# A change to a kernel

A Trainium2 kernel in raw Bass. Each change is traced through the code before it is run; then its result is given, and at the end why.

## The inputs

From the reference program:

~~~python
D_MODEL = 1024
BATCH = 1
SEQ = 512
DEPTH = 1
HEAD_DIM = 64
NSA_HEADS = 8
NSA_KV = 2
NSA_REP = NSA_HEADS // NSA_KV
RWKV_HEADS = 8
NSA_WIDTH = NSA_HEADS * HEAD_DIM
RWKV_WIDTH = RWKV_HEADS * HEAD_DIM
MIX_WIDTH = NSA_WIDTH + RWKV_WIDTH
KV_WIDTH = NSA_KV * HEAD_DIM
ROPE_DIM = HEAD_DIM // 4
ROPE_THETA = 500000.0
CMP_BLOCK = 32
CMP_STRIDE = 16
CMP_HIDDEN = 256
SEL_BLOCK = 64
SEL_TOPK = 8
WINDOW = 512
Q_BLOCK = 128
DECAY_RANK = 64
ICLR_RANK = 64
RWKV_SHIFT_WIDTH = 3 * RWKV_WIDTH + DECAY_RANK + ICLR_RANK
IN_SIZES = (NSA_WIDTH, KV_WIDTH, KV_WIDTH, KV_WIDTH, KV_WIDTH, KV_WIDTH, KV_WIDTH,
            3 * NSA_HEADS, NSA_WIDTH, RWKV_SHIFT_WIDTH, RWKV_WIDTH)
IN_WIDTH = sum(IN_SIZES)
SCALE = HEAD_DIM ** -0.5
RMS_EPS = 1e-6
GN_EPS = 64e-5
NEG_INF = -1e30
FORCE_BONUS = 1e3
DEPTH_2 = 2
CHUNK = 64
N_MIXERS = 2
MEM_LEN = 256
MEM_WIDTH = D_MODEL // 4
MEM_HEADS = 4
MEM_HEAD_DIM = MEM_WIDTH // MEM_HEADS
TOKEN_WIDTH = D_MODEL - MEM_WIDTH
GLA_HEADS = 4
def setup_inputs(seed=0):
    out = dict(first_inputs(seed))
    for name, value in second_inputs(seed + 1).items():
        if name != "x":
            out[name + "_2"] = value
    return out
def setup_inputs(seed=0):
    import zlib
    import numpy as np
    out = dict(_drawn_inputs(seed))
    spreads = {}
    factors = {'cmp_pos_k': 8.0,
     'decay_up': 8.0,
     'k_k': 3.784,
     'gn_b': 2.672,
     'mem_norm_2': 8.0,
     'gla_gate_b_2': 3.416,
     'gla_out_norm_2': 13.524,
     'mem_qk_norm_2': 8.0,
     'conv_b_2': 2.84}
    for name, (base, spread) in spreads.items():
        noise = np.random.default_rng([zlib.crc32(name.encode()), seed]).standard_normal(out[name].shape)
        drawn = base * np.exp(spread * noise) if base else spread * noise
        out[name] = __import__('jax').numpy.asarray(drawn.astype(out[name].dtype))
    for name, factor in factors.items():
        out[name] = (out[name] * factor).astype(out[name].dtype)
    return out
~~~

## The kernel

This version passes the check below. Parts that the changes do not touch are left out, as marked.

~~~python
import math
from contextlib import ExitStack
from dataclasses import dataclass
import numpy as np
import concourse.bass as bass
from concourse import mybir
F32 = mybir.dt.float32
F32R = mybir.dt.float32r
ACT = mybir.ActivationFunctionType
ALU = mybir.AluOpType
AX = mybir.AxisListType
P = 128
# ... lines 13 to 27 left out
CH = 64
NCH = T // CH
# ... lines 30 to 34 left out
GH, GK, GV = 4, 96, 192
# ... lines 36 to 81 left out
    for what in plan:
# ... lines 83 to 87 left out
    for what in plan:
# ... lines 89 to 132 left out
def product(nc, acc, left, right, first, last):
    nc.tensor.matmul(acc, lhsT=left[0], rhs=right[0], start=first, stop=False)
    nc.tensor.matmul(acc, lhsT=left[0], rhs=right[1], start=False, stop=False)
    return nc.tensor.matmul(acc, lhsT=left[1], rhs=right[0], start=False, stop=last)
class Gained:
# ... lines 138 to 153 left out
    def scalar(self, act):
# ... lines 155 to 157 left out
        for j in range(KD):
# ... lines 159 to 162 left out
            nc.scalar.activation(self.hi[:, j, :], self.x[:, j, :], ACT.Copy, scale=self.gain[:, j:j + 1]
# ... lines 164 to 174 left out
        if self.col is not None:
            act.wait_ge(self.s_ct, self.cols + 1)
            nc.scalar.activation(self.col[:, :], self.col_bank, ACT.Copy).then_inc(self.s_col, 1)
# ... lines 178 to 307 left out
        mm = product(self.nc, self.banks[half][b][:, :], self.ring.outputs(self.n0 + pos, kk % 2, b), self.src(self.order[kk]),
                     kk == 0, kk == KD - 1)
# ... lines 310 to 388 left out
class FeedForward:
# ... lines 390 to 492 left out
    def scalar(self, act):
# ... lines 494 to 496 left out
        for j in range(FT):
# ... lines 498 to 512 left out
            nc.scalar.activation(self.m_hi[:, j, :], self.m[:, :], ACT.Copy).then_inc(self.s_mh, 1)
# ... lines 514 to 536 left out
class LayerOneMemory:
    def __init__(self, nc, c):
# ... lines 539 to 547 left out
        self.kv = at("k", r + 2048 * RT_WA, "kv", [P, 4, NCH, CH])
# ... lines 549 to 562 left out
        self.en, self.vtok = at("f", x + 8192, "en", [P, 4, T]), at("n", x + 8192, "vtok", [P, 4, NCH, CH])
        s = Shelf(nc, "l1c", x + 16384)
        self.amx, self.ars, self.g_end = s.sb("amx", [P, 64]), s.sb("ars", [P, 64]), s.sb("gend", [P, 4, NCH])
        self.last = at("s", s.at, "last", [P, CH])
        self.mean, self.var = s.sb("mean", [P, 32]), s.sb("var", [P, 32])
        self.abk = at("b", b, "abk", [P, 4, 4, NCH, CH])
        self.w1 = at("n", b + 16384, "w1", [P, CMP_B // 2, CMP_H])
        s = Shelf(nc, "l1a", a)
        self.av = at("a", a, "av", [P, 4, NCH, CH])
# ... lines 572 to 574 left out
        self.mb = at("a", s.at, "mb", [P, 2, NCH, CH])
        self.s, self.s1, self.tmp = s.sb("s", [P, 2, 4, CH]), s.sb("s1", [P, 4, CH]), s.sb("tmp", [P, 4, CH])
        self.gt, self.gates = s.sb("gt", [24, T]), s.sb("gates", [P, TT, 24])
        self.mask_add, self.mask = s.sb("maskadd", [P, TT, 32]), s.sb("mask", [P, TT, 32])
# ... lines 579 to 582 left out
        self.g = at("g", s.at, "g", [P, 2, NCH, CH])
# ... lines 584 to 587 left out
        self.z, self.y = at("z", a + 36864, "z", [P, 4, NCH, CH]), at("y", a + 36864, "y", [P, 4, NCH, CH])
    def kr(self, rows, i, cs):
        return self.rt[rows, i:i + 5:4, cs]
class Sparse:
# ... lines 592 to 601 left out
    def __init__(self, nc, k, m, banks, hi, lo, projected, values):
# ... lines 603 to 608 left out
        (self.s_sw, self.s_t1, self.s_t2, self.s_rot, self.s_gs, self.s_gt, self.s_gate, self.s_xp, self.s_h, self.s_plain, self.s_ht, self.s_hid,
         self.s_kv, self.s_kc, self.s_zero, self.s_cs, self.s_d, self.s_mx, self.s_e, self.s_n, self.s_tr, self.s_pt, self.s_co,
         self.s_o) = sems(nc, "nsa", "sw", "t1", "t2", "rot", "gs", "gt", "gate", "xp", "h", "plain", "ht", "hid", "kv", "kc", "zero", "cs",
# ... lines 612 to 616 left out
    def begin(self, sp):
# ... lines 618 to 624 left out
        for kv, t0 in ((0, CT_KC), (1, CT_VC)):
            sp.dma_start(m.other[0:64, kv, :], m.ct[64:128, t0, :]).then_inc(self.i_other[kv], 16)
            sp.dma_start(m.other[64:128, kv, :], m.ct[0:64, t0, :]).then_inc(self.i_other[kv], 16)
# ... lines 628 to 633 left out
        sp.dma_start(m.mask[:, :, :], k["cmp_mask"]).then_inc(self.i_mm, 16)
    def load(self, sp, kv, i):
        c = slice(4 * i, 4 * i + 4)
        sp.dma_start(self.m.w1[:, c, :], self.k["w1v" if kv else "w1k"][:, c, :]).then_inc(self.i_w1[i], 16)
    def sync(self, sp):
        for what, n, i in self.order:
# ... lines 640 to 645 left out
        for what, n, i in self.order:
# ... lines 647 to 662 left out
        for what, n, i in self.order:
# ... lines 664 to 743 left out
    def hidden(self, pe, kv, i):
        m = self.m
        if i == 0:
            pe.wait_ge(self.s_xp, 4 * kv + 4)
        pe.wait_ge(self.i_w1[i], 16 * kv + 16)
        for j in range(4 * i, 4 * i + 4):
            mm = self.nc.tensor.matmul(self.b[kv][0:2 * CMP_N, 0:CMP_H], lhsT=m.xp[:, kv, :, :, j].rearrange("p g c -> p (g c)"),
# ... lines 751 to 786 left out
    def scalar(self, act):
        nc, m, b, N = self.nc, self.m, self.b, 64
        for what, n, i in self.order:
# ... lines 790 to 793 left out
            if what == "plain":
                act.wait_ge(self.s_h, 4 * n + 4)
                nc.scalar.activation(m.plain[:, n, :], b[n][0:2 * CMP_N, 0:CMP_H], ACT.Copy).then_inc(self.s_plain, 1)
# ... lines 797 to 803 left out
            if what == "unit":
                u = n - 2
                if 0 <= u < N:
# ... lines 807 to 810 left out
                    nc.scalar.activation(m.apt[:, u % 2, 0:w], b[2][:, 0:w], ACT.Copy).then_inc(self.s_apt, 1)
# ... lines 812 to 818 left out
            if what == "turn":
                act.wait_ge(self.s_tr, n + 1)
                nc.scalar.activation(m.pt[:, 4 * n:4 * n + 4, :], self.b[2 + n][:, :].rearrange("p (h q) -> p h q", h=4), ACT.Copy
                                     ).then_inc(self.s_pt, 1)
            if what == "mix":
# ... lines 824 to 826 left out
                nc.scalar.activation(self.hi[:, n, :], m.ct[:, CT_GN + n, :], ACT.Copy).then_inc(self.s_mhi, 1)
            yield
    def vector(self, dve):
        for what, n, i in self.order:
# ... lines 831 to 849 left out
            if what == "scores":
                self.masked(dve, n)
# ... lines 852 to 884 left out
    def inputs(self, dve, kv):
        m = self.m
        if kv == 0:
            dve.wait_ge(self.i_pos, 16)
            dve.wait_ge(self.s_rot, 2)
        for cross in range(2):
            if cross:
                dve.wait_ge(self.i_other[kv], 32)
            for half, rows in enumerate(HALVES):
                g = 1 - half if cross else half
                src = m.other[rows, kv, :] if cross else m.ct[rows, CT_KC + kv, :]
                ap = bass.AP(tensor=src.tensor, offset=src.offset + half, ap=[src.ap[0], [CMP_S, CMP_N], [2, CMP_B // 2]])
                self.nc.vector.tensor_tensor(
                    m.xp[rows, kv, g, :, :], ap, m.pos[rows, kv, :].unsqueeze(1).broadcast_to([64, CMP_N, CMP_B // 2]),
                    ALU.add).then_inc(self.s_xp, 1)
    def masked(self, dve, half):
        nc, m, C = self.nc, self.m, CMP_N
        if half == 0:
            dve.wait_ge(self.i_ma, 16)
            dve.wait_ge(self.i_mm, 16)
        dve.wait_ge(self.s_cs, 1)
        c = slice(16 * half, 16 * half + 16)
        s3 = m.sc[:, c, 0:C]
        nc.vector.tensor_tensor(s3.rearrange("p (h t) c -> p h t c", h=4),
                                self.b[half][:, :].rearrange("p (h t c) -> p h t c", h=4, t=TT)[:, :, :, 0:C],
                                m.mask_add[:, :, 0:C].unsqueeze(1).broadcast_to([P, 4, TT, C]), ALU.add).then_inc(self.s_d, 1)
        dve.wait_ge(self.s_d, 2 * half + 1)
        nc.vector.tensor_reduce(m.mx[:, c], s3, AX.X, ALU.max).then_inc(self.s_mx, 1)
        dve.wait_ge(self.s_mx, half + 1)
        nc.vector.tensor_tensor(s3, s3, m.mx[:, c].unsqueeze(2).broadcast_to([P, 16, C]), ALU.subtract).then_inc(self.s_d, 1)
    def softmax(self, dve):
# ... lines 916 to 921 left out
        nc.vector.tensor_tensor(s4, s4, m.mask[:, :, 0:C].unsqueeze(1).broadcast_to([P, 8, TT, C]), ALU.mult
# ... lines 923 to 956 left out
class Recurrent:
# ... lines 958 to 966 left out
    for n in range(26):
        order += [("level", n, 0)] + [("merge", n - 1, 0)] * (5 <= n <= 24)
    order += [("pre", n, 0) for n in range(8)] + [("gain", i, 0) for i in range(4)]
    for c in range(NCH):
        order += [("as", c, 0), ("u", c, 0), ("ds", c, 0), ("y", c, 0)]
    tail = len(order)
    order += [("mean", 0, 0), ("var", 0, 0)]
    last = len(order)
    order += [("out", i, 0) for i in range(4)]
    n = len(order)
    mixed = [RT_WA] + [RT_K + i for i in range(4)] + [RT_R + i for i in range(4)] + [RT_V + i for i in range(4)]
    levels = 6
    def __init__(self, nc, k, m, col, banks, hi, lo, sparse, s_in, projected):
        self.nc, self.k, self.m, self.col, self.b, self.hi, self.lo, self.sparse = nc, k, m, col, banks, hi, lo, sparse
        self.s_in, self.projected = s_in, projected
        self.i_lora, self.i_w0, self.i_ds, self.i_sm, self.i_la = sems(nc, "rf", "ilora", "iw0", "ids", "ism", "ila")
        (self.s_d, self.s_mix, self.s_th, self.s_w, self.s_sw, self.s_a, self.s_aa, self.s_sq, self.s_ss, self.s_max, self.s_ln,
         self.s_en, self.s_key, self.s_rk, self.s_g, self.s_eg, self.s_bs, self.s_fin) = sems(
            nc, "rf", "d", "mix", "th", "w", "sw", "a", "aa", "sq", "ss", "max", "ln", "en", "key", "rk", "g", "eg",
            "bs", "fin")
        (self.s_t, self.s_tc, self.s_p, self.s_pc, self.s_mb, self.s_lg, self.s_gc, self.s_dd, self.s_z, self.s_wv,
         self.s_dz) = sems(nc, "rc", "t", "tc", "p", "pc", "mb", "g", "gc", "dd", "z", "w", "dz")
        (self.s_pre, self.s_prec, self.s_as, self.s_rhs, self.s_pu, self.s_u, self.s_ds, self.s_s1, self.s_tmp, self.s_st,
         self.s_y, self.s_yc) = sems(nc, "rs", "pre", "prec", "as", "rhs", "pu", "u", "ds", "s1", "tmp", "st", "y", "yc")
        (self.s_sg, self.s_gb, self.s_gw, self.s_mean, self.s_cen, self.s_q, self.s_var, self.s_l, self.s_r, self.s_sc, self.s_ot,
         self.s_yn, self.s_m, self.s_mhi, self.s_mlo) = sems(nc, "ro", "sg", "gb", "gw", "mean", "cen", "q", "var", "l", "r",
                                                             "sc", "t", "yn", "m", "mhi", "mlo")
    def begin(self, sp):
        m, k = self.m, self.k
        sp.dma_start(m.lora[:, :], k["lora"]).then_inc(self.i_lora, 16)
        sp.dma_start(m.w0[:, :], k["w0"]).then_inc(self.i_w0, 16)
        sp.dma_start(m.dsum[:, :], k["decay_sum"]).then_inc(self.i_ds, 16)
    def sync(self, sp):
        for what, n, i in self.order:
            if what == "turn" and n == 0:
                sp.wait_ge(self.s_a, 4)
                sp.wait_ge(self.s_w, 4)
                sp.dma_start(self.m.small[:, :, :], self.k["small"]).then_inc(self.i_sm, 16)
                sp.dma_start(self.m.last[:, :], self.k["last"]).then_inc(self.i_la, 16)
            yield
# ... lines 1007 to 1012 stand in the diff
                                             ALU.subtract).then_inc(self.s_mlo, 1)
            yield
    def tensor(self, pe):
        nc, m, k, b = self.nc, self.m, self.k, self.b
        wa = m.rt[:, RT_WA, :]
        for what, n, i in self.order:
            if what == "decays":
                if n == 0:
                    pe.wait_ge(self.i_lora, 16)
                    pe.wait_ge(self.i_w0, 16)
                    pe.wait_ge(self.s_th, 1)
                if n >= 2:
                    pe.wait_ge(self.s_sw, n - 1)
                nc.tensor.matmul(b[n % 2][:, :], lhsT=wa[0:64, n * P:n * P + P], rhs=m.lora[0:64, :], start=True, stop=False)
                nc.tensor.matmul(b[n % 2][:, :], lhsT=k["ones"][0:1, :], rhs=m.w0[:, :], start=False, stop=True
                                 ).then_inc(self.s_w, 1)
            if what == "rates":
                if n >= 2:
                    pe.wait_ge(self.s_aa, n - 1)
                nc.tensor.matmul(b[2 + n % 2][:, :], lhsT=m.lora[64:128, n * P:n * P + P], rhs=wa[64:128, :],
                                 start=True, stop=True).then_inc(self.s_a, 1)
            if what == "squares":
                pe.wait_ge(self.s_sq, n + 1)
                if n < 2:
                    pe.wait_ge(self.s_sw, 4)
                else:
                    pe.wait_ge(self.s_max, n - 1)
                nc.tensor.matmul(b[n % 2][:, :], lhsT=k["heads"][:, :], rhs=m.eg[:, n, :], start=True, stop=True
                                 ).then_inc(self.s_ss, 1)
            if what == "decay":
                if n == 0:
                    pe.wait_ge(self.i_ds, 16)
                    pe.wait_ge(self.s_aa, 4)
                if n >= 2:
                    pe.wait_ge(self.s_eg, 2 * n - 2)
                for t in range(TT):
                    mm = nc.tensor.matmul(b[2 + n % 2][:, t * P:t * P + P], lhsT=m.sw[:, t, n * P:n * P + P], rhs=m.dsum[:, :],
                                          start=True, stop=True)
                mm.then_inc(self.s_g, 1)
# ... lines 1052 to 1062 left out
            if what == "level":
                if n < 4 * self.levels:
# ... lines 1065 to 1069 left out
            if what == "as":
                pe.wait_ge(self.s_st, n + 1)
# ... lines 1072 to 1085 left out
            if what == "ds":
                pe.wait_ge(self.s_u, n + 1)
                if n:
                    pe.wait_ge(self.s_tmp, n)
# ... lines 1090 to 1094 left out
            if what == "y":
                if n:
                    pe.wait_ge(self.s_yc, n)
                for j in range(4):
                    out = slice(CH * j, CH * j + CH)
                    for rows in HALVES:
                        nc.tensor.matmul(b[3][rows, out], lhsT=m.abk[rows, 3, j, n, :], rhs=m.vtok[rows, j, n, :],
                                         start=True, stop=False)
                    for rows in HALVES:
                        nc.tensor.matmul(b[3][rows, out], lhsT=m.abk[rows, 1, j, n, :], rhs=m.u[rows, n % 2, j, :],
                                         start=False, stop=False)
                    for rows in HALVES:
                        mm = nc.tensor.matmul(b[3][rows, out], lhsT=m.rt[rows, RT_R + j, n * CH:n * CH + CH],
                                              rhs=m.s[rows, n % 2, j, :], start=False, stop=True)
                mm.then_inc(self.s_y, 1)
            if what == "out":
                pe.wait_ge(self.s_sc, n + 1)
                for c in range(NCH):
                    for rows in HALVES:
                        mm = nc.tensor.matmul(b[n][rows, CH * c:CH * c + CH], lhsT=m.y[rows, n, c, :],
                                              rhs=k["ident"][rows, rows], start=True, stop=True)
                mm.then_inc(self.s_ot, 1)
            yield
    def turn(self, pe, n):
        m, i = self.m, n % 4
        src = m.rt[:, (RT_V, RT_B, RT_K)[n // 4] + i, :]
        if n == 0:
            pe.wait_ge(self.s_fin, 4)
        if n >= 2:
            pe.wait_ge(self.s_tc, n - 1)
        for c in range(NCH):
            for rows in HALVES:
                mm = self.nc.tensor.matmul(self.b[n % 2][rows, CH * c:CH * c + CH], lhsT=src[rows, c * CH:c * CH + CH],
                                           rhs=self.k["ident"][rows, rows], start=True, stop=True)
        mm.then_inc(self.s_t, 1)
    def pair(self, pe, n):
        m = self.m
        which, i, c0 = n // 8, n // 2 % 4, 4 * (n % 2)
        src = m.rt[:, (RT_B if which == 0 else RT_K) + i, :]
        if n >= 2:
            pe.wait_ge(self.s_pc, n - 1)
        for c in range(4):
            cs = slice((c0 + c) * CH, (c0 + c + 1) * CH)
            for rows in HALVES:
                mm = self.nc.tensor.matmul(
                    self.b[2 + n % 2][rows, 2 * CH * c:2 * CH * c + 2 * CH].rearrange("p (a t) -> p a t", a=2),
                    lhsT=src[rows, cs], rhs=m.kr(rows, i, cs), start=True, stop=True)
# ... lines 1142 to 1165 stand in the diff
                                               rhs=m.g[rows, n % 2, c, :], start=True, stop=True)
            mm.then_inc(self.s_dz, 1)
        pe.wait_ge(self.s_wv, n)
        for c in range(NCH):
            for rows in HALVES:
                mm = self.nc.tensor.matmul(self.b[3][rows, CH * c:CH * c + CH], lhsT=m.g[rows, n % 2, c, :],
                                           rhs=m.w[rows, i, c, :], start=True, stop=True)
        mm.then_inc(self.s_dd, 1)
    def pre(self, pe, n):
        m, which, i = self.m, n // 4, n % 4
        if n == 0:
            pe.wait_ge(self.s_wv, 24)
        if n >= 2:
            pe.wait_ge(self.s_prec, n - 1)
        for c in range(NCH):
            for rows in HALVES:
                left = m.abk[rows, 2, i, c, :] if which == 0 else m.ktok[rows, i, c, :]
                mm = self.nc.tensor.matmul(self.b[n % 2][rows, CH * c:CH * c + CH], lhsT=left, rhs=m.vtok[rows, i, c, :],
                                           start=True, stop=True)
        mm.then_inc(self.s_pre, 1)
    def scalar(self, act):
        nc, m, b, col = self.nc, self.m, self.b, self.col
        for what, n, i in self.order:
            if what == "low":
                act.wait_ge(self.s_mix, 1)
                nc.scalar.activation(m.rt[0:64, RT_WA, :], m.rt[0:64, RT_WA, :], ACT.Tanh).then_inc(self.s_th, 1)
            if what == "decays":
                act.wait_ge(self.s_w, n + 1)
                nc.scalar.activation(m.sw[:, n, :], b[n % 2][:, :], ACT.Sigmoid).then_inc(self.s_sw, 1)
            if what == "rates":
                act.wait_ge(self.s_a, n + 1)
                nc.scalar.activation(m.aa[:, n, :], b[2 + n % 2][:, :], ACT.Sigmoid, bias=col["a0"][:, n:n + 1]
                                     ).then_inc(self.s_aa, 1)
            if what == "squares":
                act.wait_ge(self.s_mix, n + 2)
                nc.scalar.activation(m.eg[:, n, :], m.rt[:, RT_K + n, :], ACT.Square, scale=col["k_k"][:, n:n + 1]
                                     ).then_inc(self.s_sq, 1)
            if what == "root":
                act.wait_ge(self.s_max, 4)
                nc.scalar.activation(m.eg[:, :, :], m.eg[:, :, :], ACT.Ln, scale=2.0 ** 32).then_inc(self.s_ln, 1)
                act.wait_ge(self.s_ln, 1)
                nc.scalar.activation(m.en[:, :, :], m.eg[:, :, :], ACT.Exp, scale=-0.5, bias=self.k["eps"][:, 2:3]
                                     ).then_inc(self.s_en, 1)
            if what == "decay":
                act.wait_ge(self.s_g, n + 1)
                act.wait_ge(self.s_rk, n + 1)
                nc.scalar.activation(m.eg[:, n, :], b[2 + n % 2][:, :], ACT.Exp).then_inc(self.s_eg, 1)
                nc.scalar.activation(m.en[:, n, :], b[2 + n % 2][:, :], ACT.Exp, scale=-1.0).then_inc(self.s_eg, 1)
            if what == "turn":
                out = (m.vtok, m.btok, m.ktok)[n // 4]
                if n == 0:
                    act.wait_ge(self.s_fin, 4)
                act.wait_ge(self.s_t, n + 1)
                nc.scalar.activation(out[:, n % 4, :, :], b[n % 2][:, :].rearrange("p (c t) -> p c t", t=CH), ACT.Copy
                                     ).then_inc(self.s_tc, 1)
            if what == "level" and n < 4 * self.levels:
# ... lines 1222 to 1228 stand in the diff
                if n >= 2:
                    act.wait_ge(self.s_y, n - 1)
                nc.scalar.activation(m.u[:, n % 2, :, :], b[1][:, 0:4 * CH].rearrange("p (i t) -> p i t", t=CH), ACT.Copy
                                     ).then_inc(self.s_u, 1)
            if what == "gate":
                act.wait_ge(*self.projected)
                nc.scalar.activation(m.ct[:, CT_G:CT_G + 4, :], m.ct[:, CT_G:CT_G + 4, :], ACT.Silu).then_inc(self.s_sg, 1)
            if what == "gain":
                act.wait_ge(self.s_gb, n + 1)
                nc.scalar.activation(m.ct[:, CT_G + n, :], m.ct[:, CT_G + n, :], ACT.Copy, scale=col["gn_w"][:, n:n + 1]
                                     ).then_inc(self.s_gw, 1)
            if what == "y":
                act.wait_ge(self.s_y, n + 1)
                nc.scalar.activation(m.y[:, :, n, :], b[3][:, 0:4 * CH].rearrange("p (i t) -> p i t", t=CH), ACT.Copy
                                     ).then_inc(self.s_yc, 1)
                if n >= 2:
                    self.square(act, n - 2)
            if what == "mean":
                self.square(act, NCH - 2)
                self.square(act, NCH - 1)
            if what == "var":
                act.wait_ge(self.s_var, NCH)
                nc.scalar.activation(m.var[:, :], m.var[:, :], ACT.Ln, scale=1.0 / HD, bias=self.k["eps"][:, 1:2]
                                     ).then_inc(self.s_l, 1)
                act.wait_ge(self.s_l, 1)
                nc.scalar.activation(m.var[:, :], m.var[:, :], ACT.Exp, scale=-0.5).then_inc(self.s_r, 1)
            if what == "out":
                act.wait_ge(self.s_m, n + 1)
                nc.scalar.activation(self.hi[:, 4 + n, :], m.ct[:, CT_G + n, :], ACT.Copy).then_inc(self.s_mhi, 1)
            yield
    def square(self, act, c):
        m = self.m
        act.wait_ge(self.s_cen, c + 1)
        if c >= 2:
            act.wait_ge(self.s_var, c - 1)
        self.nc.scalar.activation(m.ysq[:, c % 2, :, :], m.y[:, :, c, :], ACT.Square).then_inc(self.s_q, 1)
    def shift(self, dve, n):
        nc, m, j = self.nc, self.m, self.mixed[n]
        p, d = m.rt[:, j, :], m.mixd[:, n % 2, :]
        if n >= 2:
            dve.wait_ge(self.s_mix, n - 1)
        dve.wait_ge(self.s_in, n + 1)
        nc.vector.tensor_tensor(d[:, 1:T], p[:, 0:T - 1], p[:, 1:T], ALU.subtract)
        nc.vector.tensor_scalar(d[:, 0:1], p[:, 0:1], -1.0, None, ALU.mult).then_inc(self.s_d, 1)
        dve.wait_ge(self.s_d, n + 1)
        nc.vector.scalar_tensor_tensor(out=p, in0=d, scalar=self.col["mu"][:, j - RT_R:j - RT_R + 1], in1=p, op0=ALU.mult, op1=ALU.add
                                       ).then_inc(self.s_mix, 1)
    def vector(self, dve):
        nc, m, b = self.nc, self.m, self.b
        for what, n, i in self.order:
            if what == "low":
                self.shift(dve, 0)
            if what == "decays":
                self.shift(dve, 1 + n)
            if what == "rates":
                self.shift(dve, 5 + n)
            if what == "squares":
                self.shift(dve, 9 + n)
                dve.wait_ge(self.s_ss, n + 1)
                nc.vector.tensor_scalar(m.eg[:, n, :], b[n % 2][:, :], 1e-24, None, ALU.max).then_inc(self.s_max, 1)
            if what == "key":
                self.key(dve, n)
            if what == "decay":
                self.decay(dve, n)
            if what == "pair":
                which, j, c0 = n // 8, n // 2 % 4, 4 * (n % 2)
                if n == 0:
                    dve.wait_ge(self.i_sm, 16)
                    dve.wait_ge(self.i_la, 16)
                    dve.wait_ge(*self.projected)
                if n == 8:
                    dve.wait_ge(self.sparse.s_h, 8)
                dve.wait_ge(self.s_p, n + 1)
                dst = m.abk[:, 2 * which:2 * which + 2, j, c0:c0 + 4, :].rearrange("p a c t -> p c a t")
                nc.vector.tensor_tensor(dst, b[2 + n % 2][:, :].rearrange("p (c a t) -> p c a t", c=4, a=2),
                                        m.small[:, 0:2, :].unsqueeze(1).broadcast_to([P, 4, 2, CH]), ALU.mult
                                        ).then_inc(self.s_pc, 1)
# ... lines 1306 to 1316 stand in the diff
                if n == 0:
                    dve.wait_ge(self.sparse.s_co, 4)
                dve.wait_ge(self.s_pre, n + 1)
                nc.vector.tensor_copy((m.av if n < 4 else m.kv)[:, n % 4, :, :],
                                      b[n % 2][:, :].rearrange("p (c t) -> p c t", t=CH)).then_inc(self.s_prec, 1)
                if n == 7:
# ... lines 1323 to 1330 stand in the diff
            if what == "ds" and n < NCH - 1:
                dve.wait_ge(self.s_s1, n + 1)
                dve.wait_ge(self.s_ds, n + 1)
                nc.vector.tensor_tensor(m.tmp[:, :, :], b[2][:, 0:4 * CH].rearrange("p (i t) -> p i t", t=CH), m.s1[:, :, :],
                                        ALU.add).then_inc(self.s_tmp, 1)
# ... lines 1336 to 1341 stand in the diff
                if n == 0:
                    dve.wait_ge(self.s_sg, 1)
                g = m.bonus[:, n, :]
                nc.vector.scalar_tensor_tensor(out=g, in0=g, scalar=self.col["gn_b"][:, n:n + 1], in1=m.ct[:, CT_G + n, :],
                                               op0=ALU.add, op1=ALU.mult).then_inc(self.s_gb, 1)
            if what == "y":
                if n >= 1:
                    self.centre(dve, n - 1)
                if n >= 3:
                    self.variance(dve, n - 3)
            if what == "mean":
                self.centre(dve, NCH - 1)
                for c in (NCH - 3, NCH - 2):
                    self.variance(dve, c)
            if what == "var":
                self.variance(dve, NCH - 1)
            if what == "out":
                yn, g = m.yn[:, n, :], m.ct[:, CT_G + n, :]
                if n == 0:
                    dve.wait_ge(self.s_r, 1)
                    self.scale(dve, 0)
                if n < 3:
                    self.scale(dve, n + 1)
                dve.wait_ge(self.s_ot, n + 1)
                dve.wait_ge(self.s_gw, 4)
                nc.vector.tensor_tensor(yn, b[n][:, :], g, ALU.mult).then_inc(self.s_yn, 1)
                dve.wait_ge(self.s_yn, n + 1)
                nc.vector.tensor_tensor(g, yn, m.bonus[:, n, :], ALU.add).then_inc(self.s_m, 1)
            yield
    def centre(self, dve, c):
        nc, m = self.nc, self.m
        y, mean = m.y[:, :, c, :], m.mean[:, 4 * c:4 * c + 4]
        dve.wait_ge(self.s_yc, c + 1)
        nc.vector.tensor_reduce(mean, y, AX.X, ALU.add).then_inc(self.s_mean, 1)
        dve.wait_ge(self.s_mean, c + 1)
        nc.vector.scalar_tensor_tensor(out=y, in0=mean.unsqueeze(2).broadcast_to([P, 4, CH]), scalar=-1.0 / HD, in1=y,
                                       op0=ALU.mult, op1=ALU.add).then_inc(self.s_cen, 1)
    def variance(self, dve, c):
        dve.wait_ge(self.s_q, c + 1)
        self.nc.vector.tensor_reduce(self.m.var[:, 4 * c:4 * c + 4], self.m.ysq[:, c % 2, :, :], AX.X, ALU.add
                                     ).then_inc(self.s_var, 1)
    def scale(self, dve, i):
        y = self.m.y[:, i, :, :]
        self.nc.vector.tensor_tensor(y, y, self.m.var[:, i:i + 29:4].unsqueeze(2).broadcast_to([P, NCH, CH]), ALU.mult
                                     ).then_inc(self.s_sc, 1)
    def key(self, dve, j):
        nc, m, col = self.nc, self.m, self.col
        r, kk, key = m.rt[:, RT_R + j, :], m.rt[:, RT_KK + j, :], m.rt[:, RT_K + j, :]
        tmp = m.mixd[:, j % 2, :]
        if j == 0:
            dve.wait_ge(self.s_mix, 13)
            dve.wait_ge(self.s_en, 1)
            dve.wait_ge(self.s_aa, 4)
        nc.vector.scalar_tensor_tensor(out=kk, in0=key, scalar=col["k_k"][:, j:j + 1], in1=m.en[:, j, :], op0=ALU.mult,
                                       op1=ALU.mult).then_inc(self.s_key, 1)
        nc.vector.tensor_scalar(tmp, m.aa[:, j, :], -1.0, col["k_a"][:, j:j + 1], ALU.add, ALU.mult).then_inc(self.s_key, 1)
        dve.wait_ge(self.s_key, 4 * j + 2)
        nc.vector.scalar_tensor_tensor(out=key, in0=tmp, scalar=1.0, in1=key, op0=ALU.add, op1=ALU.mult).then_inc(self.s_key, 1)
        dve.wait_ge(self.s_key, 4 * j + 3)
        nc.vector.scalar_tensor_tensor(out=m.bonus[:, j, :], in0=r, scalar=col["r_k"][:, j:j + 1], in1=key, op0=ALU.mult,
                                       op1=ALU.mult).then_inc(self.s_rk, 1)
        nc.vector.tensor_tensor(m.aa[:, j, :], m.aa[:, j, :], kk, ALU.mult).then_inc(self.s_key, 1)
    def decay(self, dve, j):
        nc, m = self.nc, self.m
        r, key, v = (m.rt[:, t + j, :] for t in (RT_R, RT_K, RT_V))
        eg, en = m.eg[:, j, :], m.en[:, j, :]
        dve.wait_ge(self.s_eg, 2 * j + 2)
        dve.wait_ge(self.s_key, 4 * j + 4)
        dve.wait_ge(self.s_rk, j + 1)
        nc.vector.tensor_tensor(r, r, eg, ALU.mult)
        nc.vector.tensor_tensor(key, key, en, ALU.mult)
        nc.vector.tensor_tensor(m.aa[:, j, :], m.aa[:, j, :], en, ALU.mult)
        k3 = m.rt[:, RT_KK + j, :].rearrange("p (c t) -> p c t", t=CH)
        g3 = eg.rearrange("p (c t) -> p c t", t=CH)
        nc.vector.scalar_tensor_tensor(out=k3[:, :, 1:CH], in0=k3[:, :, 1:CH], scalar=-1.0, in1=g3[:, :, 0:CH - 1],
                                       op0=ALU.mult, op1=ALU.mult)
        nc.vector.tensor_scalar(k3[:, :, 0], k3[:, :, 0], -1.0, None, ALU.mult)
        nc.vector.tensor_copy(m.g_end[:, j, :], g3[:, :, CH - 1])
        dve.wait_ge(self.s_bs, j + 1)
        nc.vector.tensor_tensor(m.bonus[:, j, :], self.b[j % 2][:, :], v, ALU.mult).then_inc(self.s_fin, 1)
# ... lines 1422 to 1442 stand in the diff
            nc.vector.tensor_tensor(m.z[:, i, :, :], self.b[2][:, :].rearrange("p (c t) -> p c t", t=CH), m.z[:, i, :, :], ALU.add
                                    ).then_inc(self.s_z, 1)
        dve.wait_ge(self.s_dd, n - 3)
        nc.vector.tensor_tensor(m.w[:, i, :, :], self.b[3][:, :].rearrange("p (c t) -> p c t", t=CH), m.w[:, i, :, :], ALU.add
                                ).then_inc(self.s_wv, 1)
class MemoryNorm:
    n = 3
    def __init__(self, nc, tag, k, mem_gain, mem, m_hi, m_lo, sqm, m_rstd, m_col, m_bank, col_bank, k_gain, gain, s_in):
        self.nc, self.k, self.mem_gain = nc, k, mem_gain
        self.mem, self.hi, self.lo, self.sqm = mem, m_hi, m_lo, sqm
        self.m_rstd, self.m_col = m_rstd, m_col
        self.m_bank, self.col_bank = m_bank, col_bank
        self.k_gain, self.gain, self.s_in = k_gain, gain, s_in
        (self.i_mem, self.s_hi, self.s_lo, self.s_msq, self.s_mss, self.s_ln, self.s_r, self.s_ct, self.s_col,
         self.s_g) = sems(nc, tag, "imem", "hi", "lo", "msq", "mss", "ln", "r", "ct", "col", "g")
    def pair(self, j):
        return self.hi[:, j, :], self.lo[:, j, :]
    def ready(self, pe, j):
        pe.wait_ge(self.s_lo, j + 1)
    def begin(self, sp):
        sp.dma_start(self.mem[:, :, :], self.k["mem"]).then_inc(self.i_mem, 16)
    def sync(self, sp):
        return
        yield
    def split(self, act):
        for j in range(KD):
            self.nc.scalar.activation(self.hi[:, j, :], self.mem[:, j, :], ACT.Copy, scale=self.mem_gain[:, j:j + 1]
                                      ).then_inc(self.s_hi, 1)
    def scalar(self, act):
        nc = self.nc
        act.wait_ge(self.i_mem, 16)
        self.split(act)
        for j in range(4):
            nc.scalar.activation(self.sqm[:, j, :], self.mem[:, j, :], ACT.Square).then_inc(self.s_msq, 1)
        yield
        for j in range(4, KD):
            act.wait_ge(self.s_mss, j - 3)
            nc.scalar.activation(self.sqm[:, j % 4, :], self.mem[:, j, :], ACT.Square).then_inc(self.s_msq, 1)
        act.wait_ge(self.s_mss, KD)
# ... lines 1482 to 1487 left out
        nc.scalar.activation(self.m_col[:, :], self.col_bank[:, 0:2], ACT.Copy).then_inc(self.s_col, 1)
# ... lines 1489 to 1522 left out
class MemoryAgain:
# ... lines 1524 to 1541 left out
    def scalar(self, act):
        act.wait_ge(*self.free)
        for j in range(KD):
            if j % 4 == 0:
                act.wait_ge((self.i_a, self.i_b)[j // 4], 16)
            self.nc.scalar.activation(self.hi[:, j, :], self.tile(j), ACT.Copy, scale=self.gain[:, j:j + 1]
# ... lines 1548 to 1564 left out
class JoinedNorm:
# ... lines 1566 to 1569 left out
        self.hi, self.lo, self.sq, self.rows, self.r1, self.rstd, self.banks = hi, lo, sq, rows, r1, rstd, banks
# ... lines 1571 to 1579 left out
    def scalar(self, act):
        nc = self.nc
        for j in range(KD):
# ... lines 1583 to 1586 left out
            if j >= KD // 2:
                for i in (2 * j - KD, 2 * j - KD + 1):
                    nc.scalar.activation(self.hi[:, i, :], self.x[:, i, :], ACT.Copy, scale=self.both[:, i:i + 1]
# ... lines 1590 to 1599 left out
        nc.scalar.activation(self.rows, self.rows, ACT.Exp, scale=-0.5).then_inc(self.s_row, 1)
        act.wait_ge(self.s_wide, 1)
        nc.scalar.activation(self.rstd[:, :], self.banks[1][:, :], ACT.Copy).then_inc(self.s_rstd, 1)
        act.wait_ge(self.s_wide, 2)
        nc.scalar.activation(self.r1[:, :], self.banks[0][:, :], ACT.Copy).then_inc(self.s_r1, 1)
        yield
        act.wait_ge(self.s_ct, 1)
        nc.scalar.activation(self.col[:, :], self.col_bank, ACT.Copy).then_inc(self.s_col, 1)
# ... lines 1608 to 1666 left out
class Bias:
    n = 6
    def __init__(self, nc, tag, k, shelf, strip, lam, banks, small, banks_free):
        self.nc, self.k, self.strip, self.lam = nc, k, strip, lam
        self.table, self.bucket = shelf.sb("table", [RB, DH]), shelf.sb("bucket", [RB, REL])
        self.row, self.lv = shelf.sb("row", [DH, REL]), shelf.sb("lv", [1, 2, 2, HD])
# ... lines 1673 to 1682 left out
    def begin(self, sp):
# ... lines 1684 to 1686 left out
        sp.dma_start(self.lv[:, :, :, :].rearrange("p a b d -> p (a b d)"), k["lam"]).then_inc(self.i_l, 16)
# ... lines 1688 to 1726 left out
    def vector(self, dve):
        nc, lv, lam = self.nc, self.lv, self.lam
        dve.wait_ge(self.i_l, 16)
        nc.vector.tensor_tensor(self.prod[:, :, :], lv[:, :, 0, :], lv[:, :, 1, :], ALU.mult).then_inc(self.s_d, 1)
# ... lines 1731 to 1796 left out
class MemoryAttention:
# ... lines 1798 to 1811 left out
    def scalar(self, act):
# ... lines 1813 to 1823 left out
        for s in range(N + 3):
# ... lines 1825 to 1835 left out
            if 0 <= u < N:
# ... lines 1837 to 1839 left out
                nc.scalar.activation(self.pt[:, u % 2, :], self.b_t[:, :], ACT.Copy).then_inc(self.s_pt, 1)
            yield
        for j in range(2):
            act.wait_ge(self.s_tr, self.j0 + j + 1)
            nc.scalar.activation(self.hi[:, j, :], self.b_s[j][:, :], ACT.Copy).then_inc(self.s_hi, 1)
# ... lines 1845 to 1941 left out
class DiffAttention:
# ... lines 1943 to 1980 left out
    def lift(self, act, h):
        act.wait_ge(self.s_ss, 2 * h + 1)
        self.nc.scalar.activation(self.rq[:, h % 3, :], self.b_t[:, 0:8], ACT.Copy).then_inc(self.s_lift, 1)
# ... lines 1984 to 2001 left out
    def scalar(self, act, a, b):
        nc, N = self.nc, len(self.units)
        for what, n in self.order[a:b]:
# ... lines 2005 to 2010 left out
            if what == "turn":
                act.wait_ge(self.s_tr, n + 1)
                nc.scalar.activation(self.hi[:, n, :], self.b_t[:, :], ACT.Copy, scale=self.og[:, 0:1]).then_inc(self.s_mhi, 1)
# ... lines 2014 to 2016 left out
    def exponentials(self, act, n):
        nc, N = self.nc, len(self.units)
        u = n - 2
        if 0 <= u < N:
# ... lines 2021 to 2025 left out
            nc.scalar.activation(self.pt[:, u % 2, 0:w], self.b_t[:, 0:w], ACT.Copy).then_inc(self.s_pt, 1)
# ... lines 2027 to 2055 left out
        for i, (what, n) in enumerate(self.order[a:b], a):
# ... lines 2057 to 2121 left out
        for what, n in self.order[a:b]:
# ... lines 2123 to 2196 left out
        for what, n in self.order[a:b]:
# ... lines 2198 to 2216 left out
class Projection:
# ... lines 2218 to 2282 left out
    def vector(self, dve, guard, before=()):
# ... lines 2284 to 2292 left out
        self.left = work
    def copy(self, act, job):
# ... lines 2295 to 2297 left out
        for t in range(job.width):
            self.nc.scalar.activation(job.outs[:, t, :], job.banks[t // 2][:, (t % 2) * SLAB:(t % 2) * SLAB + SLAB], ACT.Copy,
# ... lines 2300 to 2338 left out
    after = {1: [0, 1, 2], 3: [3, 4, 5]}
# ... lines 2340 to 2352 left out
class GatedLinear:
    order = gated_order()
    def __init__(self, nc, tag, k, s, over, t_over, la_over, small, qk, s_evd, qk_at, vt, s_eva, v_at, r_at, gated, hi, lo, banks, gain, norm, memory,
# ... lines 2356 to 2373 left out
        self.S, self.o = over.sb("S", [GK, 2, NCH - 1, GV]), over.sb("o", [P, TT, 2, GV])
        self.i_in = sems(nc, tag, "igw", "igb", "ipre", "ipast", "ifut")
        (self.s_z, self.s_ab, self.s_ex, self.s_ln, self.s_la, self.s_g, self.s_eg, self.s_v, self.s_s, self.s_sc, self.s_st,
         self.s_kt, self.s_kc, self.s_ms, self.s_o, self.s_kv, self.s_f, self.s_oc, self.s_q, self.s_l, self.s_r, self.s_on,
         self.s_sg, self.s_tr, self.s_m, self.s_mhi, self.s_mlo) = sems(
            nc, tag, "z", "ab", "ex", "ln", "la", "g", "eg", "v", "s", "sc", "st", "kt", "kc", "ms", "o", "kv", "f", "oc", "q",
# ... lines 2380 to 2383 left out
        for what, h, i in self.order[a:b]:
# ... lines 2385 to 2394 left out
        for what, h, i in self.order[a:b]:
# ... lines 2396 to 2404 left out
        for what, h, i in self.order[a:b]:
# ... lines 2406 to 2420 left out
    def gates(self, pe):
# ... lines 2422 to 2427 left out
        for t in range(TT):
            z = self.banks[t][:, 0:GH * GK]
            nc.tensor.matmul(z, lhsT=self.qk[96:112, 0, t * P:t * P + P], rhs=self.gw[96:112, :], start=True, stop=False)
            nc.tensor.matmul(z, lhsT=self.k["ones"][96:97, :], rhs=self.gb[96:97, :], start=False, stop=True
                             ).then_inc(self.s_z, 1)
# ... lines 2433 to 2453 left out
    def turn(self, pe, h):
        pe.wait_ge(self.s_st, h + 1)
# ... lines 2456 to 2460 left out
    def state(self, pe, h, i):
# ... lines 2462 to 2467 left out
        for c in range(2 * i, min(2 * i + 2, NCH - 1)):
# ... lines 2469 to 2500 left out
    def scalar(self, act, a, b):
        nc = self.nc
        for what, h, i in self.order[a:b]:
            if what == "gates":
                for t in range(TT):
                    act.wait_ge(self.s_z, t + 1)
# ... lines 2507 to 2524 left out
            if what == "turn":
# ... lines 2526 to 2528 left out
                nc.scalar.activation(self.kdt[:, h % 2, :, :], self.X[:, 0:TT * GK].rearrange("p (t c) -> p t c", t=TT),
                                     ACT.Copy).then_inc(self.s_kc, 1)
# ... lines 2531 to 2538 left out
            if what == "mix":
                act.wait_ge(self.s_m, h + 1)
                nc.scalar.activation(self.hi[:, h, :], self.tile(h), ACT.Copy).then_inc(self.s_mhi, 1)
            yield
    def evacuate(self, act, h, f):
# ... lines 2544 to 2547 left out
        nc.scalar.activation(self.o[:, 2 * f:2 * f + 2, h % 2, :], self.W[:, 0:2 * GV].rearrange("p (t d) -> p t d", t=2),
                             ACT.Copy).then_inc(self.s_oc, 1)
# ... lines 2550 to 2560 left out
        for what, h, i in self.order[a:b]:
# ... lines 2562 to 2597 left out
    def pick(self, dve, h):
# ... lines 2599 to 2611 left out
        nc.vector.tensor_tensor(self.ke[:, h % 2, :].rearrange("p (c t) -> p c t", t=CH),
                                self.qk[0:GK, GH + h, :].rearrange("p (c t) -> p c t", t=CH),
                                ends.unsqueeze(2).broadcast_to([GK, NCH, CH]), ALU.mult).then_inc(self.s_st, 1)
    def step(self, dve, h, i):
        nc = self.nc
        ends = self.eg[:, h % 2, :].rearrange("p (c t) -> p c t", t=CH)
        for c in range(2 * i, min(2 * i + 2, NCH - 1)):
            kv = (self.Y, self.Z)[c % 2][0:GK, 0:GV]
            dve.wait_ge(self.s_o, 7 * h + c + 1)
            if c == 0:
                nc.vector.tensor_copy(self.S[:, h % 2, 0, :], kv).then_inc(self.s_kv, 1)
                continue
            dve.wait_ge(self.s_kv, 7 * h + c)
            nc.vector.scalar_tensor_tensor(out=self.S[:, h % 2, c, :], in0=self.S[:, h % 2, c - 1, :],
                                           scalar=ends[:, c, CH - 1:CH], in1=kv, op0=ALU.mult, op1=ALU.add
# ... lines 2627 to 2683 left out
class Layer:
    def __init__(self, proj, rows, ff, slots=(), s_slot=None, opening=()):
        self.proj, self.rows, self.ff, self.slots, self.s_slot = proj, rows, ff, dict(slots), s_slot
# ... lines 2687 to 2703 left out
    def vector(self, dve, before=()):
        proj, rows = self.proj, self.rows
# ... lines 2706 to 2713 left out
        yield from rows[0].vector(dve, lambda: proj.left)
# ... lines 2715 to 2723 left out
class PassedLayer:
    def __init__(self, proj, rows, ff, slots=(), s_slot=None, opening=()):
        self.proj, self.rows, self.ff, self.slots, self.s_slot = proj, rows, ff, dict(slots), s_slot
# ... lines 2727 to 2742 left out
    def vector(self, dve, before=()):
        proj, rows = self.proj, self.rows
# ... lines 2745 to 2752 left out
        yield from rows[0].vector(dve, lambda: proj.left)
# ... lines 2754 to 2794 left out
        rows = []
# ... lines 2796 to 2829 left out
    D4, S = banks[0:4], banks[4:8]
# ... lines 2831 to 2835 left out
    before = JoinedNorm(nc, "jn", u.norms, k, x, col(C_FINAL), col(C_ATT), both, Shelf(nc, "jn", sc_at + 9216), c.hi, c.lo, c.sq[:, 0:2, :], sqb[0:2, 0, :], c.sm,
                        c.rstd, S[0:2], c.col, S[3][:, 292:296], u.s_x, ring.s_mm, u.base + 8)
# ... lines 2838 to 2887 left out
    rows = [PassedRows(nc, u.s_stop, 2, ring, ring.add(a["w_out20"]), (D4, [S[0], S[1], S[3], S[2]]), src, OUT_ORDER, ready, x,
                       u.s_x, free)]
    after = u.norm(1, C_FFN, banks[4], u.s_x, lambda j: 8 + j + 1, rows[0].n0)
# ... lines 2891 to 2905 left out
def third_layer(u, low, kt1, vt1, at_k1, at_v1):
# ... lines 2907 to 2914 left out
    s.at += 4 * (2 * (NCH - 1) * GV + TT * 2 * GV)
    D4, S = banks[4:8], banks[0:4]
    done = low.ff.down[1].n0 + low.ff.down[1].tiles
    before = u.norm(2, C_ATT + 24, S[0], u.s_x, lambda j: 16 + j + 1, low.ff.down[0].n0, S[3][:, 292:296])
# ... lines 2919 to 2964 left out
    rows = u.output(6, a["w_out21"], src, OUT_ORDER, ready, (D4, S))
    after = u.norm(3, C_FFN + 24, S[0], u.s_x, lambda j: 24 + j + 1, rows[0].n0)
# ... lines 2967 to 3026 left out
def first_layer(nc, k, a, col, cols, x, c, m, banks):
    D4, S = banks[0:4], banks[4:8]
# ... lines 3029 to 3066 left out
    with nc.Block() as block:
        @block.sync
        def _(sp):
# ... lines 3070 to 3081 left out
            sp.wait_ge(recurrent.s_rhs, NCH)
# ... lines 3083 to 3093 left out
        def _(dve):
# ... lines 3095 to 3102 left out
            for _ in proj.left:
# ... lines 3104 to 3108 left out
            dve.wait_ge(recurrent.s_y, NCH)
# ... lines 3110 to 3158 left out
def shape_constants():
    f = np.float32
    c = {}
    c["ident"] = np.eye(P, dtype=f)
    pair = np.kron(np.eye(2, dtype=f), np.ones((HD, HD), f))
# ... lines 3164 to 3223 left out
def lay_out(a):
# ... lines 3225 to 3236 left out
    for s in "kv":
# ... lines 3238 to 3240 left out
    x["cmp_pos"] = np.stack([a["cmp_pos_" + s][0].reshape(CMP_B // 2, P).T for s in "kv"], 1)
# ... lines 3242 to 3291 left out
~~~

## The check

Each version is built for the chip and then run in the instruction-level simulator with its race detector on. The run must end, and the outputs must be finite and agree with the reference within bounds. A version can fail by a data race, a semaphore race, a deadlock, NaN or inf, wrong values, a read of memory that it has not written, or a refusal by the build. The simulator fills memory that was never written with NaN and refuses most reads of bytes that still belong to an earlier tile.

## Change 1, to the kernel above

~~~diff
--- before.py
+++ after.py
@@ -1007,6 +1007,20 @@
     def gpsimd(self, pool):
         m = self.m
         for what, n, i in self.order:
+            if what == "level":
+                if n == 0:
+                    pool.wait_ge(self.i_sm, 16)
+                    pool.wait_ge(self.i_la, 16)
+                    pool.wait_ge(self.s_pc, 16)
+                    self.masked(pool, 0)
+                if n + 1 < 4 * self.levels:
+                    self.masked(pool, n + 1)
+            if what == "as" and n < NCH - 1:
+                pool.wait_ge(self.s_st, n + 1)
+                if n:
+                    pool.wait_ge(self.s_tmp, n)
+                self.nc.gpsimd.tensor_tensor(m.s1[:, :, :], m.s[:, n % 2, :, :], m.kv[:, :, n, :], ALU.add
+                                             ).then_inc(self.s_s1, 1)
             if what == "out":
                 pool.wait_ge(self.s_mhi, n + 1)
                 self.nc.gpsimd.tensor_tensor(self.lo[:, 4 + n, :], m.ct[:, CT_G + n, :], self.hi[:, 4 + n, :].bitcast(F32),
@@ -1142,24 +1156,30 @@
         mm.then_inc(self.s_p, 1)
     def level_g(self, pe, n):
         m, lv, i = self.m, n // 4, n % 4
-        pe.wait_ge(self.s_mb, n + 1)
+        if lv:
+            pe.wait_ge(self.s_mb, n + 1)
+        else:
+            pe.wait_ge(self.s_wv, n + 1)
         if n < 2:
             pe.wait_ge(self.s_tc, 12)
         else:
             pe.wait_ge(self.s_gc, n - 1)
-        if lv:
-            pe.wait_ge(self.s_z, n - 3)
+        if lv >= 2:
+            pe.wait_ge(self.s_z, n - 7)
         for c in range(NCH):
             for rows in HALVES:
+                left = m.mb[rows, n % 2, c, :] if lv else m.w[rows, i, c, :]
                 rhs = m.z[rows, i, c, :] if lv else self.k["ident"][rows, rows]
-                mm = self.nc.tensor.matmul(self.b[n % 2][rows, CH * c:CH * c + CH], lhsT=m.mb[rows, n % 2, c, :], rhs=rhs,
-                                           start=True, stop=True)
+                mm = self.nc.tensor.matmul(self.b[n % 2][rows, CH * c:CH * c + CH], lhsT=left, rhs=rhs, start=True, stop=True)
         mm.then_inc(self.s_lg, 1)
     def level_d(self, pe, n):
         m, lv, i = self.m, n // 4, n % 4
         pe.wait_ge(self.s_gc, n + 1)
         if lv < self.levels - 1:
-            pe.wait_ge(self.s_z, n)
+            if n == 4:
+                pe.wait_ge(self.s_pc, 16)
+            else:
+                pe.wait_ge(self.s_z, n - 4)
             for c in range(NCH):
                 for rows in HALVES:
                     mm = self.nc.tensor.matmul(self.b[2][rows, CH * c:CH * c + CH], lhsT=m.w[rows, i, c, :],
@@ -1222,7 +1242,8 @@
                 act.wait_ge(self.s_lg, n + 1)
                 if n >= 6:
                     act.wait_ge(self.s_dd, n - 5)
-                nc.scalar.activation(m.g[:, n % 2, :, :], b[n % 2][:, :].rearrange("p (c t) -> p c t", t=CH), ACT.Copy
+                out = m.g[:, n % 2, :, :] if n >= 4 else m.z[:, n, :, :]
+                nc.scalar.activation(out, b[n % 2][:, :].rearrange("p (c t) -> p c t", t=CH), ACT.Copy
                                      ).then_inc(self.s_gc, 1)
             if what == "u":
                 act.wait_ge(self.s_pu, n + 1)
@@ -1306,11 +1327,8 @@
             if what == "level":
                 if n == 0:
                     dve.wait_ge(self.s_pc, 16)
-                    self.masked(dve, 0)
                 if n >= 6:
                     self.update(dve, n - 2)
-                if n + 1 < 4 * self.levels:
-                    self.masked(dve, n + 1)
                 if n < 4:
                     self.update(dve, n)
             if what == "pre":
@@ -1323,8 +1341,6 @@
                     nc.vector.memset(m.s[:, 0, :, :], 0.0).then_inc(self.s_st, 1)
                     dve.wait_ge(self.s_prec, 8)
             if what == "as":
-                dve.wait_ge(self.s_st, n + 1)
-                nc.vector.tensor_tensor(m.s1[:, :, :], m.s[:, n % 2, :, :], m.kv[:, :, n, :], ALU.add).then_inc(self.s_s1, 1)
                 dve.wait_ge(self.s_as, n + 1)
                 nc.vector.tensor_tensor(m.rhs[:, n % 2, :, :], b[0][:, 0:4 * CH].rearrange("p (i t) -> p i t", t=CH),
                                         m.av[:, :, n, :], ALU.add).then_inc(self.s_rhs, 1)
@@ -1336,6 +1352,7 @@
                 dve.wait_ge(self.s_tmp, n + 1)
                 if n:
                     dve.wait_ge(self.s_y, n)
+                    dve.wait_ge(self.s_s1, n)
                 nc.vector.tensor_tensor(m.s[:, (n + 1) % 2, :, :], m.tmp[:, :, :],
                                         m.g_end[:, :, n].unsqueeze(2).broadcast_to([P, 4, CH]), ALU.mult).then_inc(self.s_st, 1)
             if what == "gain":
@@ -1422,21 +1439,19 @@
     def mask(self, lv):
         v = self.m.small[:, 3 + lv, :] if lv < 5 else self.m.last[:, :]
         return v.unsqueeze(1).broadcast_to([P, NCH, CH])
-    def masked(self, dve, n):
+    def masked(self, pool, n):
         m, lv, i = self.m, n // 4, n % 4
-        if n >= 2:
-            dve.wait_ge(self.s_lg, n - 1)
+        if n >= 6:
+            pool.wait_ge(self.s_lg, n - 1)
         if 2 <= n < 6:
-            dve.wait_ge(self.s_wv, n - 1)
-        self.nc.vector.tensor_tensor(m.mb[:, n % 2, :, :], m.abk[:, 0, i, :, :], self.mask(lv), ALU.mult).then_inc(self.s_mb, 1)
+            pool.wait_ge(self.s_wv, n - 1)
+        self.nc.gpsimd.tensor_tensor(m.mb[:, n % 2, :, :], m.abk[:, 0, i, :, :], self.mask(lv), ALU.mult).then_inc(self.s_mb, 1)
     def update(self, dve, n):
         nc, m, lv, i = self.nc, self.m, n // 4, n % 4
         eye = m.small[:, 2, :].unsqueeze(1).broadcast_to([P, NCH, CH])
         if lv == 0:
             dve.wait_ge(self.s_mb, n + 1)
             nc.vector.tensor_tensor(m.w[:, i, :, :], m.mb[:, n % 2, :, :], eye, ALU.add).then_inc(self.s_wv, 1)
-            dve.wait_ge(self.s_gc, n + 1)
-            nc.vector.tensor_tensor(m.z[:, i, :, :], m.g[:, n % 2, :, :], eye, ALU.add).then_inc(self.s_z, 1)
             return
         if lv < self.levels - 1:
             dve.wait_ge(self.s_dz, n - 3)
~~~

### Trace

1. Hunks in order.
 - `gpsimd`: Pool gains `masked` (writes `m.mb`, inc `s_mb`) and the `s1` add (reads `m.s`, `m.kv`, inc `s_s1`, only n < 7).
 - `level_g`: at lv 0 the stationary operand is `m.w`, guarded by `s_wv`; the `s_z` wait becomes n-7 for lv >= 2.
 - `level_d`: the `s_z` wait becomes n-4, with `s_pc` 16 at n = 4.
 - ACT: for n < 4 the copy goes to `m.z[:, n]` instead of `m.g`.
 - DVE: loses `masked`, the `s1` add and its `s_st` wait; `ds` gains `s_s1` >= n.
 - `masked`: `s_lg` wait from n >= 6 only. `update`: lv 0 no longer writes `z`.

2. Value of the new `z`. Before, `z` was the transpose of `mb` per 64-block plus `eye`. Now `w = mb + eye` is transposed by `lhsT=left` against `ident`, which gives the transpose of `mb` plus identity. The arithmetic is the same. `m.w` was already a stationary operand in `level_d`, and `z` has the shape [P,4,8,64], so slice n matches the 512 columns of the bank.

3. Is `z` written before its first read? `level_g(4)` reads `z[0]` after `s_gc` >= 3, `level_g(5)` reads `z[1]` after 4, and `level_g(6)` and `level_g(7)` have 5 and 6. Each exceeds the needed 1, 2, 3, 4. DVE's read-modify-write of `z[0]` in `update(4)` waits for `s_dz` >= 1, which PE issues after the wait of `level_g(4)`. Order carried.

4. Count of `s_z`. Increments now come only from `update(4..19)`, 16 in all. `level_g(8)` needs the result of `update(4)`: 8-7 = 1. `level_g(13)` needs that of `update(9)`: 6 = 13-7. `level_g(23)` needs that of `update(19)`: 16 = 23-7. The old total was 20, with offset n-3. The counts match.

5. Bank 2 and bank 3 in `level_d`. At n = 4 bank 2 was last read by the pair evacuations, and `s_pc` 16 covers them, bank 3 (pair 15) included. At n = 5 the wait is `s_z` >= 1, the DVE read of bank 2 for n = 4. At n = 19 it is 15, the read by `update(18)`. Bank 3 keeps `pe.wait_ge(self.s_wv, n)`; at n = 4 this is 4, at n = 5 it is 5, which is `update(4)`. Covered.

6. `mb` slots, two of them. At level 0 PE no longer reads `mb`; only DVE's `w` add does. `masked(2)` overwrites slot 0 after `s_wv` >= 1, `masked(3)` slot 1 after 2, `masked(4)` slot 0 after 3 (`update(2)`), `masked(5)` slot 1 after 4. `masked(6)` replaces what `level_g(4)` reads and waits for `s_lg` >= 5. `masked(23)` waits for 22, which is `level_g(21)`. The dropped `s_lg` waits for n = 2..5 protected a read that no longer exists.

7. `w` gains a PE reader at level 0. `update(4)` overwrites `w[0]` only after `s_dd` >= 1. PE issues that product after `level_g(0..3)`, and the Trainium skill's tensor engine page states that MATMULs start and complete in program order. The new write follows the new read.

8. `g` is first written at n = 4 and 5, and PE's `level_d` reads it. ACT at n = 6 keeps `s_dd` >= 1, at n = 7 `s_dd` >= 2. Banks 0 and 1 are reused after `s_gc` >= n-1. No gap there.

9. Could the level chain stop? Pool does `masked(0)` and `masked(1)`; DVE `update(0)` gives `s_wv` 1; PE `level_g(0)` proceeds; Pool `masked(2)` proceeds. At n = 6: `masked(6)` is issued in Pool's step 5 and needs `level_g(4)`, which needs `s_mb` 5 and `s_gc` 3. `level_g(8)` needs `update(4)`, in DVE's step 6, which needs `level_d(4)`, in PE's step 5. At the end, `update(23)` sits in step 25 and `level_d(23)` in step 24. No cycle among printed lines. How Pool's generators are woven with the sparse branch is left out, so a queue-order cycle there cannot be judged.

10. Inputs of Pool's mask: `i_sm`, `i_la` and `s_pc` 16 precede `masked(0)`, so `small`, `last` and `abk[:, 0]` exist. All operands are in SBUF, legal for Pool. `last` shares bytes with `mean` and `var`; the first `centre` follows `s_yc`, then `s_y`, then PE's earlier `s_mb` 24, so Pool's last read is over.

11. Pool `s1` at n = 0: does it see `kv`? It waits only for `s_st` >= 1, while `dve.wait_ge(self.s_prec, 8)` stays on DVE after the memset. The memset is issued after the copy of `pre` 7. The Trainium skill describes the Vector queue as strict FIFO, with the next op not starting until the pipe is empty, but warns that this is not a visibility fence for the next same-engine instruction. Here the reader is another engine waiting on the later instruction's completion. `decay` relies on the same pattern: its unsignalled writes to `r` and `key` are published by the last op's `s_fin`. The suspicion is weak; it leaves a small residual risk.

12. Pool `s1` in middle and last trips. n = 3: `s_st` >= 4 gives `s[1]`, and `s_tmp` >= 3 frees `s1` from the DVE add of n = 2. DVE's write of `s[(n+1)%2]` at n = 3 hits `s[0]`, read by Pool at n = 2; `s_s1` >= 3 covers it, and the `tmp` step already waited for 4. The last Pool add is n = 6, and `ds` runs for n < 7, so the missing eighth increment has no printed waiter.

13. Removed DVE `s_st` wait: the `rhs` slot n%2 is still protected through `s_as` >= n+1, as PE issues `as` n after `u` n-2. `av` keeps DVE's `s_prec` 8 wait. `sp.wait_ge(recurrent.s_rhs, NCH)` still implies that `kv` has been read: `rhs` 7 follows `ds` 6, which waits for `s_s1` >= 7.

14. Aliasing of `mb` and `z` with earlier tenants: Pool's first `mb` write follows `s_pc` 16, and ACT's first `z` write follows `s_lg` 1, itself after `s_wv` 1. Both inherit DVE's earlier waits. Sparse DVE work between `pair` 15 and `level` 0 is not visible.

15. Weighing: no printed line fails. The riskiest new access is Pool's read of `m.kv` in the `s1` add, closed by `pool.wait_ge(self.s_st, n + 1)`, whose first increment comes from a memset queued behind the `kv` copies. The forecast is a pass, with doubt left for the unseen Pool interleaving.

Verdict before the run: it passes the check (chance of passing: 83 in 100).

### Result

The version passed the check. It also gave the right result on a Trainium2 chip.

## Why change 1 passed

A near version failed with a data race:

~~~text
RaceCondition: Single-core race (core 0)
WRITE(b_whi_50) without proper synchronization with prior op READ(l1a_s_95) which is Pool instruction #79, but this WRITE is only synchronized with Pool instructions through #76.
Prior Instruction I-6302 :  PL TensorTensor wait:S[rs_tmp]>=7 out=[dt.float32@l1a_s1_96_set:[[256, 128], [1, 256]]] in=[dt.float32@l1a_s_95_set+256:[[512, 128], [1, 256]], dt.float32@l1k_kv_66_set+448:[[2048, 128], [512, 4], [1, 64]]] op=AluOpType.add  update:S[rs_s1]++1
Current Instruction I-5426 : DVE TensorCopy wait:S[b_mm]>=29 out=[dt.float32r@b_whi_50_set:[[4096, 128], [1, 1024]]] in=[dt.float32@b_raw_49_set+2048:[[3072, 128], [1, 1024]]]  update:S[b_whi]++1
~~~

From that version to this one:

~~~diff
--- before.py
+++ after.py
@@ -1016,5 +1016,5 @@
                 if n + 1 < 4 * self.levels:
                     self.masked(pool, n + 1)
-            if what == "as":
+            if what == "as" and n < NCH - 1:
                 pool.wait_ge(self.s_st, n + 1)
                 if n:
~~~

The easiest place to break was the end of the `s1` adds. Their `s_s1` increments are consumed only by `ds`, which DVE runs for `n < NCH - 1`.

With `if what == "as" and n < NCH - 1:` Pool issues seven adds, n = 0 to 6. DVE's `ds` 6 does `dve.wait_ge(self.s_s1, n + 1)`, value 7, so every Pool read of `m.s` and `m.kv` is complete before DVE goes on to later work.

The near version lacked the guard. Its message shows the extra add: wait `S[rs_tmp]>=7`, `l1a_s_95_set+256` (slot 1) and `l1k_kv_66_set+448` (7 × 64), so n = 7. Its increment, the eighth, has no printed waiter. DVE's later write of `b_whi_50`, in memory that `l1a_s_95` had used, was ordered with Pool only through #76, while the read is #79.

In the kernel before the change that eighth add existed too, but on DVE.

The rule comes from the message: a write over an earlier tenant's bytes must be synchronized with the last read of them, on whichever engine it runs.

The level chain also holds: `s_z` has 16 increments, and `s_z >= n - 7` asks for 1 at n = 8 and 16 at n = 23.

The trace in hindsight. The forecast was right. Steps 12 and 13 decided it: the last Pool add is n = 6, and `ds` 6 waits for `s_s1` 7. The trace noted that no eighth increment is awaited, but did not say that an eighth add would be an unordered read. Step 9 left Pool's interleaving with the left-out sparse branch open, and step 14 the unseen sparse DVE work; the pass shows no deadlock and no race there. Step 11's doubt, `kv` published through the later memset's `s_st`, raised no race in the simulator. The chip run gave the right result, which does not prove that order for every schedule.

To carry over. When work moves to another engine, compare its last trip with the last trip that waits for its semaphore. An extra trip whose result is unused still reads and writes memory that a later tile may take.
